# A change to a kernel

A Trainium2 kernel in raw Bass. Each change is traced through the code before it is run; then its result is given, and at the end why.

## The inputs

From the reference program:

~~~python
D_MODEL = 1024
BATCH = 1
SEQ = 512
DEPTH = 2
DEC_BATCH = 8
DEC_SEQ = 1
PAST_LEN = 4096
PAGE_SIZE = 128
N_MEM = 256
E_SSM = D_MODEL // 2
SSM_GROUP = 16
N_SSM_GROUPS = E_SSM // SSM_GROUP
SSM_STATE = 64
DT_MIN = 1e-3
DT_MAX = 1e-1
E_CONV = D_MODEL // 2
CONV_WIDTH = 31
E_XATT = D_MODEL // 2
N_XHEADS = 4
XHEAD_DIM = E_XATT // N_XHEADS
EPS = 1e-6
IN_SIZES = (E_SSM, E_SSM, 2 * E_CONV, E_CONV, E_XATT, E_XATT, D_MODEL, D_MODEL, D_MODEL)
IN_TOTAL = int(sum(IN_SIZES))
IN_SPLITS = [int(v) for v in np.cumsum(IN_SIZES)[:-1]]
kernel_name = "s5_conformer_memxattn_gated_hybrid_step"
~~~

The reference program's inputs, by name, type and shape:

~~~text
x_prompt: float32 [1, 512, 1024]
x_sample: float32 [8, 1, 1024]
mem_prompt: float32 [1, 256, 1024]
state_ssm_re: float32 [2, 8, 32, 64]
state_ssm_im: float32 [2, 8, 32, 64]
state_conv: float32 [2, 8, 30, 512]
cache_mem_k: float32 [2, 8, 256, 4, 128]
cache_mem_v: float32 [2, 8, 256, 4, 128]
norm_g: float32 [2, 1024]
w_in: float32 [2, 1024, 6656]
ssm_a_re: float32 [2, 32, 64]
ssm_a_im: float32 [2, 32, 64]
ssm_log_dt: float32 [2, 32]
ssm_b_re: float32 [2, 32, 64, 16]
ssm_b_im: float32 [2, 32, 64, 16]
ssm_c_re: float32 [2, 32, 16, 64]
ssm_c_im: float32 [2, 32, 16, 64]
ssm_d: float32 [2, 512]
w_glu: float32 [2, 512, 512]
b_glu: float32 [2, 512]
w_br_ssm: float32 [2, 512, 1024]
conv_w: float32 [2, 31, 512]
conv_b: float32 [2, 512]
conv_ln_g: float32 [2, 512]
conv_ln_b: float32 [2, 512]
w_br_conv: float32 [2, 512, 1024]
mem_norm_g: float32 [2, 1024]
w_k: float32 [2, 1024, 512]
w_v: float32 [2, 1024, 512]
w_br_xatt: float32 [2, 512, 1024]
w_out: float32 [2, 1024, 1024]
final_norm_g: float32 [1024]
~~~

## The kernel

This version passes the check below. Parts that the changes do not touch are left out, as marked.

~~~python
from contextlib import ExitStack
import concourse.bass as bass
from concourse import mybir
F32 = mybir.dt.float32
F32R = mybir.dt.float32r
ALU = mybir.AluOpType
ACT = mybir.ActivationFunctionType
AX = mybir.AxisListType
P = 128
D = 1024
SEQ = 512
LAYERS = 2
NB = 8
MEM = 256
KT = D // P
E = 512
ET = E // P
HEADS = 4
G, H, S = 32, 16, 64
Q = G // 2
QH = Q // 2
T = 8
C = SEQ // T
TAPS = 31
HC = 4 * C + 4
EPS = 1e-6
SCALE = P ** -0.5
XC = NB + 1 + C
UC = NB + C + NB
YC = NB + C
# ... lines 31 to 39 left out
    def run(self, ins):
        self.n += 1
        ins.then_inc(self.sem, 1)
        self.eng.wait_ge(self.sem, self.n)
# ... lines 44 to 46 left out
def build(nc, x_prompt, x_sample, mem_prompt, state_ssm_re, state_ssm_im, state_conv, cache_mem_k,
# ... lines 48 to 52 left out
    def sb(name, shape, dt=F32):
        return ctx.enter_context(nc.sbuf_tensor(name, shape, dt))
    def sem(name):
        return ctx.enter_context(nc.semaphore(name))
    with ctx:
# ... lines 58 to 63 left out
        wd_at = nc.sbuf_base
        w_dir = sb("w_dir", [P, 2, 12 * P])
        q = sb("q", [P, ET, 2, HC])
# ... lines 67 to 75 stand in the diff
        stat = sb("stat", [P, 64])
        s0 = sb("s0", [P, 2, NB, Q])
        sn = sb("sn", [P, 2, NB, Q])
# ... lines 79 to 91 left out
        def at(base, off, limit, name, shape, dt=F32):
            n = 1
            for d in shape[1:]:
                n *= d
            assert off + n <= limit, (name, off + n, limit)
            return nc.alloc_sbuf_tensor_at(name, shape, dt, offset=base + 4 * off)
        def zr(name, off, shape):
            return at(z_at, off, 12 * 2 * HC, name, shape)
        def ur(name, off, shape):
            return at(u_at, off, ET * 2 * HC, name, shape)
        def rr(name, off, shape):
            return at(r_at, off, rlen, name, shape)
# ... lines 104 to 107 left out
        vx = at(v_at, 0, 10**6, "vx", [P, ET, 16, C + 4])
        u = ur("u", 0, [P, ET, 2, HC])
        prow = ur("prow", 0, [88, P])
# ... lines 111 to 134 stand in the diff
        oxs = rr("oxs", 7168, [32, E])
        pT = rr("pT", 9216, [P, HEADS, 2, SEQ])
        sq = rr("sq", 9216, [P, 4, 2, HC])
# ... lines 138 to 148 stand in the diff
        cv = at(v_at, 0, 10**6, "cv", [P, ET, 2, 2, 2 * (C + 4) * 2])
        cs = rr("cs", 8320, [P, ET, NB, TAPS])
        cst = rr("cst", 9312, [P, NB, TAPS])
# ... lines 152 to 158 stand in the diff
        nss = rr("nss", 12144, [NB, E])
        tj = rr("tj", 11624, [P, 2, HC])
# ... lines 161 to 163 left out
        acc_ps = [ctx.enter_context(nc.psum_tensor(f"acc{i}", [P, 2, 512], F32)) for i in range(2)]
        mp = ctx.enter_context(nc.psum_tensor("mp", [P, 4, 512], F32))
        u_dram = nc.dram_tensor("u_scratch", (E, 2, HC), F32).ap()
        y_dram = nc.dram_tensor("y_scratch", (E, 2, HC), F32).ap()
        k_dram = nc.dram_tensor("k_scratch", (G, H, T * H), F32).ap()
# ... lines 169 to 173 left out
        layer_left = {e: sem(f"layer_left_{e}") for e in ("sp", "pe", "act")}
# ... lines 175 to 179 left out
        sm = {n: sem(n) for n in """
            x_in mem_in consts x_tr x_ev mem_sq mem_var mem_rt mem_nrm mem_tr mem_ev mem_out fin_sq fin_used
            fin_var fin_rt fin_y fin_tr fin_ev fin_out0 fin_out1 fin_out2 fin_out3 fin_out_s""".split()}
        entered = {e: sem(f"entered_{e}") for e in ("sp", "pe")}
        per = """
# ... lines 185 to 192 stand in the diff
            st_in=32 st_tr=1 st_ev=1 vs_tr=2 vs_ev=1 vo_out=48 acc_done=4 mean_done=1
            cent_done=4 lsq_done=4 lsq_used=1 lvar_done=1 lrstd_done=1 ln_done=4 ln_silu=4 br_b_done=4
# ... lines 195 to 198 left out
        acc_ready, acc_free, d_loaded = ([sm[f"{n}{i}"] for i in range(2)] for n in ("acc_ready", "acc_free", "d_loaded"))
        def wait(eng, l, name, value):
            eng.wait_ge(sm[name], l * per[name] + value)
# ... lines 202 to 220 left out
        def _(sp):
            xp = x_prompt[0].rearrange("(c i s) d -> s c i d", s=2, i=4)
            for s in range(2):
                sp.dma_start(xrow[s * C:(s + 1) * C, :, :], xp[s]).then_inc(sm["x_in"], 16)
# ... lines 225 to 229 left out
            def ring_load(src, slot, n):
                sp.wait_ge(w_staged_free, n + 1)
                sp.dma_start(w_st[:, slot, :].rearrange("p (k c) -> p k c", c=P), src).then_inc(w_loaded[slot], 16)
            with sp.Fori(0, LAYERS) as l:
# ... lines 234 to 238 left out
                def section(name, pairs, cols, first=0, src=win):
                    sp.sem_inc(entered["sp"], 1)
                    with sp.Fori(first, first + pairs) as it:
                        for k, col in enumerate(cols):
                            ring_load(src[:, :, bass.ds(col(it), P)], k, l * UNITS + unit[name] + it * 2 + k)
                def straight(c0):
                    return [lambda it, k=k: (it * 2 + k) * P + c0 for k in range(2)]
# ... lines 246 to 254 left out
                        (56, 8, mem_norm_g[l].rearrange("(k p) -> k p", p=P)),
                        (80, 8, final_norm_g.rearrange("(k p) -> k p", p=P)))
# ... lines 257 to 263 stand in the diff
                        if i - 2 == 3:
                            wait(sp, l, "acc_ready0", 1)
                        else:
                            wait(sp, l, "kv_used", i - 1 - (i > 5))
                    sp.dma_start(w_dir[:, i % 2, 0:2 * E].rearrange("p (k c) -> p k c", c=E),
                                 src[:, 2 * (i % 4):2 * (i % 4) + 2, :]).then_inc(d_loaded[i % 2], 16)
                kv_load(0)
                kv_load(1)
                for ri, src in enumerate((ssm_c_re, ssm_c_im)):
                    for half in range(2):
                        for e in range(2):
                            cv = src[l].rearrange("(f q e) h p -> f e q h p", e=2, f=2)[half, e]
                            sp.dma_start(crow[:, ri, half, e * S:(e + 1) * S], cv).then_inc(sm["c_in"], 16)
                for ri, src in enumerate((ssm_b_re, ssm_b_im)):
                    bv = src[l].rearrange("(q e) p h -> e p q h", e=2)
                    for e in range(2):
                        sp.dma_start(bT[e * S:(e + 1) * S, ri, :, :], bv[e]).then_inc(sm["b_in"], 16)
                for ri, src in enumerate((state_ssm_re, state_ssm_im)):
                    sp.dma_start(srow[:, ri, :], src[l].rearrange("b (q e) p -> (b q) (e p)", e=2)).then_inc(sm["s_in"], 16)
                for i in range(2, 8):
                    kv_load(i)
                section("q", 1, straight(5 * E), first=1)
                wait(sp, l, "kv_ev", 2)
# ... lines 287 to 313 stand in the diff
                Ug = U[:, :, :, :].rearrange("p q e c -> p (q e) c")
                for t in range(T):
                    sp.dma_start(Ug[t * H:(t + 1) * H, :, NB:NB + C], ug[:, :, t // 4, (t % 4) * C:(t % 4 + 1) * C]).then_inc(sm["U_in"], 16)
                for a in range(2):
                    sp.dma_start(Ug[0:H, :, 4 * a:4 * a + 4], ug[:, :, a, 4 * C:HC]).then_inc(sm["U_in"], 16)
# ... lines 319 to 326 stand in the diff
                    else:
                        wait(sp, l, "y_done", 1)
# ... lines 329 to 335 stand in the diff
                section("zb", 1, straight(4 * E))
                sp.dma_start(conv_s[l, :, 0:TAPS - 2, :], state_conv[l, :, 1:TAPS - 1, :]).then_inc(sm["vo_out"], 16)
# ... lines 338 to 342 left out
                for t in range(T):
                    sp.dma_start(yg[:, :, t // 4, (t % 4) * C:(t % 4 + 1) * C], Ug[t * H:(t + 1) * H, :, NB:YC]).then_inc(sm["y_out"], 16)
                for a in range(2):
                    sp.dma_start(yg[:, :, a, 4 * C:HC], Ug[0:H, :, 4 * a:4 * a + 4]).then_inc(sm["y_out"], 16)
# ... lines 347 to 354 left out
                def branch_load(it, jj):
                    wait(sp, l, "acc_ready1", it * 6 + use["gates"] // 2 - 1 + jj)
                    sp.sem_inc(entered["sp"], 1)
# ... lines 358 to 391 left out
                sp.sem_inc(entered["sp"], 1)
# ... lines 393 to 442 left out
        def _(pe):
            def transpose(out, in_, n):
                return pe.transpose(out, in_, ident[0:n, 0:n])
# ... lines 446 to 467 left out
            with pe.Fori(0, LAYERS) as l:
                pe.drain().then_inc(layer_left["pe"], 1)
                pe.wait_ge(layer_go, l + 1)
                def split_product(pair, use_n, slot, n, hi, lo):
                    pe.wait_ge(w_staged_free, n + 3)
                    wait(pe, l, f"acc_free{pair}", use_n + 1)
# ... lines 474 to 479 left out
                def in_section(name, first, pairs):
                    pe.sem_inc(entered["pe"], 1)
                    with pe.Fori(first, first + pairs) as it:
                        for k in range(2):
                            split_product(k, it + use[name] // 2, k, l * UNITS + unit[name] + it * 2 + k, h_hi, h_lo)
# ... lines 485 to 489 left out
                wait(pe, l, "dt_wide", 1)
                wait(pe, l, "p_in", 16 * 11)
# ... lines 492 to 498 stand in the diff
                last.then_inc(sm["par_tr"], 1)
                wait(pe, l, "var_done", 1)
# ... lines 501 to 505 left out
                for i in range(8):
                    wait(pe, l, f"d_loaded{i % 2}", 16 * (i // 2 + 1))
                    if i % 4 == 0:
                        wait(pe, l, f"acc_free{i // 4}", 1)
# ... lines 510 to 526 left out
                in_section("q", 0, 2)
                def scores(i):
                    if i < 2:
# ... lines 530 to 535 stand in the diff
                        last = pe.matmul(mp[:, 2 * (i % 2) + hd // 2, (hd % 2) * MEM:(hd % 2 + 1) * MEM],
                                         q[:, hd, i // 2, (i % 2) * P:(i % 2 + 1) * P], kT[:, hd, :], start=True, stop=True)
                    last.then_inc(sm["sc_done"], 1)
                def turn_probabilities(i):
                    wait(pe, l, "p_norm", i + 1)
                    for hd in range(HEADS):
                        for m in range(2):
                            j = 2 * hd + m
                            last = transpose(mp[:, 2 * (i % 2) + j // 4, (j % 4) * P:(j % 4 + 1) * P],
# ... lines 545 to 550 stand in the diff
                turn_probabilities(1)
# ... lines 552 to 556 left out
                for hd in range(HEADS):
                    wait(pe, l, "pT_ev", 3 if hd < 2 else 4)
                    if hd == 0:
                        wait(pe, l, "pT_ev", 4)
# ... lines 561 to 583 stand in the diff
                    last = transpose(mp[:, 3, m * 32:(m + 1) * 32], ps[:, m * P:(m + 1) * P], 32)
# ... lines 585 to 593 stand in the diff
                pe.sem_inc(entered["pe"], 1)
                for hd in range(HEADS):
                    last = transpose(mp[:, 3, hd * 32:(hd + 1) * 32], oxs[:, hd * P:(hd + 1) * P], 32)
                last.then_inc(sm["oxT_tr"], 1)
                def state_inputs(f):
                    wait(pe, l, "wt_done", f + 1)
                    wait(pe, l, *(("k_free", 1), ("y_ev", 4))[f])
                    for ri in range(2):
                        for r in range(QH):
                            j = ri * QH + r
                            last = transpose(mp[:, j // 4, (j % 4) * P:(j % 4 + 1) * P], wt[:, ri, r, :], P)
                    last.then_inc(sm["w_tr"], 1)
# ... lines 606 to 627 stand in the diff
                    wait(pe, l, "x_done", f + 1)
                    wait(pe, l, *(("s_free", 1), ("k_free", 2))[f])
                    for e in range(2):
                        for r in range(QH):
                            out = mp[:, 2 * e + r // 4, (r % 4) * YC:(r % 4 + 1) * YC]
                            pe.matmul(out, Mt[:, 2 * r + e, :], U[:, f * QH + r, e, 0:YC], start=True, stop=False)
                            for ri in range(2):
# ... lines 635 to 641 stand in the diff
                outputs(0)
# ... lines 643 to 730 left out
        def _(act):
            steps = Steps(act, act_steps)
            act.wait_ge(sm["mem_in"], 16)
            for m in range(2):
                steps.run(act.activation(memn0[:, 0:4, :].rearrange("p k m -> p (k m)"), mrow[:, m, :], ACT.Square,
                                         accum_out=stat[:, m:m + 1]))
# ... lines 737 to 751 left out
            with act.Fori(0, LAYERS) as l:
# ... lines 753 to 757 left out
                def section(name, first, pairs, evac, bump=None):
                    with act.Fori(first, first + pairs) as it:
                        for k in range(2):
                            wait(act, l, f"acc_ready{k}", it + use[name] // 2 + 1)
                            high(k, l * (UNITS // 2) + unit[name] // 2 + it + 2)
                            evac(it, k)
# ... lines 764 to 775 left out
                act.activation(tiny[:, 0, :], vec[:, 64:80], ACT.Exp).then_inc(sm["dt_exp"], 1)
# ... lines 777 to 780 left out
                act.copy(ktok[:, :, :], acc_ps[0][:, :, :]).then_inc(sm["kv_ev"], 1)
                wait(act, l, "kv_ev", 1)
                act.sem_inc(acc_free[0], 1)
                wait(act, l, "acc_ready1", 1)
                act.copy(vtok[:, :, :], acc_ps[1][:, :, :]).then_inc(sm["kv_ev"], 1)
                wait(act, l, "kv_ev", 2)
                act.sem_inc(acc_free[1], 1)
                wait(act, l, "kT_tr", 1)
                act.copy(kT[:, :, :].rearrange("p h m -> p (h m)"), mp[:, 2:4, :].rearrange("p b c -> p (b c)")).then_inc(sm["kT_ev"], 1)
                def tile(ap, i):
                    return ap[:, bass.ds(i, 1), :, :].rearrange("p i a c -> p (i a) c")
                def to_q(it, k):
                    act.copy(tile(q, it * 2 + k), acc_ps[k][:, :, 0:HC]).then_inc(acc_free[k], 1)
                section("q", 0, 2, to_q)
                wait(act, l, "acc_free1", use["u"] // 2 + 1)
                act.sem_inc(sm["q_ev"], 4)
                def exps(i):
                    wait(act, l, "nb_done", i + 1)
                    if i >= 2:
                        wait(act, l, "pT_tr", i - 1)
                    for hd in range(HEADS):
                        last = act.activation(pr[:, i % 2, hd, :], mp[:, 2 * (i % 2) + hd // 2, (hd % 2) * MEM:(hd % 2 + 1) * MEM],
                                              ACT.Exp, bias=stat[:, 16 + 4 * i + hd:17 + 4 * i + hd], scale=SCALE,
                                              accum_out=stat[:, 32 + 4 * i + hd:33 + 4 * i + hd])
                    last.then_inc(sm["exp_done"], 1)
                def keep_probabilities(i):
                    wait(act, l, "pT_tr", i + 1)
# ... lines 808 to 813 stand in the diff
                wait(act, l, "par_ev", 1)
                def to_u(it, k):
                    act.copy(tile(u, it * 2 + k), acc_ps[k][:, :, 0:HC]).then_inc(acc_free[k], 1)
# ... lines 817 to 823 left out
                def to_v(i):
# ... lines 825 to 828 left out
                    act.activation(sg[:, i % 2, :, :], acc_ps[0][:, :, 0:HC], ACT.Sigmoid).then_inc(sm["val_ev"], 1)
                    wait(act, l, "val_ev", 2 * i + 1)
                    act.sem_inc(acc_free[0], 1)
# ... lines 832 to 835 left out
                    act.copy(v_s[:, i, :].rearrange("p (a c) -> p a c", a=2), acc_ps[1][:, :, 4 * C:HC]).then_inc(sm["val_ev"], 1)
                    wait(act, l, "val_ev", 2 * i + 2)
                    act.sem_inc(acc_free[1], 1)
                to_v(0)
                to_v(1)
                keep_probabilities(2)
# ... lines 842 to 862 stand in the diff
                        for b in range(2):
# ... lines 864 to 875 stand in the diff
                section("za", 0, 2, to_z(0))
                gelu_outputs(1)
                section("zb", 0, 1, to_z(1))
# ... lines 879 to 886 left out
                for i in range(ET):
                    wait(act, l, f"acc_ready{i % 2}", use["glu"] // 2 + i // 2 + 1)
                    wait(act, l, "sg_free", 4 + i + 1)
                    act.activation(sg[:, i % 2, :, :], acc_ps[i % 2][:, :, 0:HC], ACT.Sigmoid,
                                   bias=vec[:, 16 + i:17 + i]).then_inc(sm["glu_sg"], 1)
                    wait(act, l, "glu_sg", i + 1)
                    act.sem_inc(acc_free[i % 2], 1)
                for i in range(ET):
                    wait(act, l, "ln_done", i + 1)
                    act.activation(acc(i), acc(i), ACT.Silu, bias=vec[:, 28 + i:29 + i]).then_inc(sm["ln_silu"], 1)
                with act.Fori(0, 4) as it:
                    for m in range(6):
# ... lines 899 to 901 left out
                        act.activation(sg[:, m % 2, :, :], acc_ps[0][:, :, 0:HC], ACT.Sigmoid).then_inc(sm["gate_sg"], 1)
                        wait(act, l, "gate_sg", it * 6 + m + 1)
                        act.sem_inc(acc_free[0], 1)
# ... lines 905 to 915 left out
            for i in range(4):
# ... lines 917 to 919 left out
                act.copy(yrow[:, i % 2, :], mp[:, 2 * (i % 2):2 * (i % 2) + 2, :].rearrange("p b c -> p (b c)")).then_inc(sm["fin_ev"], 1)
            act.wait_ge(sm["fin_tr"], 5)
            act.copy(ysr[:, :], mp[0:NB, 0:2, :].rearrange("p b c -> p (b c)")).then_inc(sm["fin_ev"], 1)
        @block.vector
        def _(dve):
            steps = Steps(dve, dve_steps)
            run = steps.run
            def tt(out, a, b, op):
                run(dve.tensor_tensor(out, a, b, op))
# ... lines 929 to 941 left out
            ts(stat[:, 6:8], stat[:, 0:2], 1.0 / D, EPS, ALU.mult, ALU.add)
            dve.reciprocal(stat[:, 4:6], stat[:, 6:8]).then_inc(sm["mem_var"], 1)
            dve.wait_ge(sm["mem_rt"], 1)
# ... lines 945 to 950 stand in the diff
            dve.sem_inc(sm["sg_free"], 2)
            with dve.Fori(0, LAYERS) as l:
# ... lines 953 to 957 left out
                dve.tensor_copy(prow[64:80, :].rearrange("q (e p) -> q e p", e=2),
                                dtrow[64:80, :].unsqueeze(2).to_broadcast([16, 2, S])).then_inc(sm["dt_wide"], 1)
                wait(dve, l, "sq_used", KT)
                ts(rs[:, :, :], mp[:, 0:2, 0:HC], 1.0 / D, EPS, ALU.mult, ALU.add)
                dve.reciprocal(rs[:, :, :], rs[:, :, :]).then_inc(sm["var_done"], 1)
# ... lines 963 to 969 stand in the diff
                for k in range(KT):
# ... lines 971 to 1028 left out
                def scores_max(i):
# ... lines 1030 to 1033 left out
                    dve.sem_inc(sm["nb_done"], 1)
                def probabilities(i):
                    wait(dve, l, "exp_done", i + 1)
# ... lines 1037 to 1058 stand in the diff
                probabilities(3)
                def input_matrices(f):
                    if f:
                        wait(dve, l, "w_tr", 1)
                    qs = slice(f * QH, (f + 1) * QH)
# ... lines 1064 to 1066 left out
                    ta = t1[:, 0:QH * T * H].rearrange("p (q s h) -> p q s h", q=QH, h=H)
# ... lines 1068 to 1075 left out
                def output_matrices(f):
                    if f:
                        wait(dve, l, "y_done", 1)
                    qs = slice(f * QH, (f + 1) * QH)
                    p = [pw[:, i, qs, :].unsqueeze(3).to_broadcast([P, QH, T + 1, H]) for i in range(2)]
                    c = [cT[:, i, qs, :].unsqueeze(2).to_broadcast([P, QH, T + 1, H]) for i in range(2)]
                    ta = t1[:, :].rearrange("p (q s h) -> p q s h", q=QH, h=H)
# ... lines 1083 to 1092 left out
                def convolution(i):
                    wait(dve, l, "v_done", i + 1)
                    run(dve.tensor_copy(v_last[:, i, :].rearrange("p (c t) -> p c t", t=T), vx[:, i, 8:16, C:C + 4].rearrange("p t c -> p c t")))
                    run(dve.memset(vx[:, i, :, 0:4], 0.0))
                    run(dve.tensor_copy(vx[:, i, 0:8, 4:], vx[:, i, 8:16, 3:3 + C]))
                    o = cacc[:, i % 2, :, :]
                    for k in range(TAPS):
                        src = vx[:, i, 8 - k % 8:16 - k % 8, 4 - k // 8:4 - k // 8 + C]
                        w = taps[:, i, TAPS - 1 - k:TAPS - k]
                        if k == 0:
                            ts(o, src, w, vec[:, 20 + i:21 + i], ALU.mult, ALU.add)
                        else:
# ... lines 1105 to 1122 stand in the diff
                        run(dve.tensor_copy(pm[:, m, :, :].rearrange("p b c -> p (b c)")[:, hd:hd + 7 * 36 + 1:36],
                                            mp[:, 3, m * 32 + hd:(m + 1) * 32:HEADS]))
                dve.sem_inc(sm["pm_ev"], 1)
# ... lines 1126 to 1136 left out
                def take_inputs(f):
                    wait(dve, l, "s_done", f + 1)
# ... lines 1139 to 1148 stand in the diff
                def scan(f):
                    qs = slice(f * QH, (f + 1) * QH)
                    def level(k, first, n):
                        d = 1 << k
                        dst = X[:, :, :, NB + 1 + first:XC:2 * d]
                        src = X[:, :, :, NB + 1 + first - d:XC - d:2 * d]
                        m = 2 * QH * n
                        ta = t1[:, 0:m].rearrange("p (a q n) -> p a q n", a=2, n=n)
# ... lines 1157 to 1173 left out
                    a = [pw[:, i, qs, 1:2].to_broadcast([P, QH, NB]) for i in range(2)]
                    ta = t1[:, 0:QH * NB].rearrange("p (q b) -> p q b", b=NB)
                    for i, (x, y, op) in enumerate(((0, 1, ALU.subtract), (1, 0, ALU.add))):
# ... lines 1177 to 1194 stand in the diff
                take_inputs(0)
                scan(0)
# ... lines 1197 to 1314 left out
~~~

## The check

Each version is built for the chip and then run in the instruction-level simulator with its race detector on. The run must end, and the outputs must be finite and agree with the reference within bounds. A version can fail by a data race, a semaphore race, a deadlock, NaN or inf, wrong values, a read of memory that it has not written, or a refusal by the build. The simulator fills memory that was never written with NaN and refuses most reads of bytes that still belong to an earlier tile.

## Change 1, to the kernel above

~~~diff
--- before.py
+++ after.py
@@ -67,9 +67,10 @@
         sg = sb("sg", [P, 2, 2, HC])
         ident = sb("ident", [P, P])
         ones = sb("ones", [P, P])
+        eye2 = sb("eye2", [2 * H, H])
         vec = sb("vec", [P, 88])
         cw = sb("cw", [P, TAPS * ET])
-        dcol = sb("dcol", [H, G])
+        dcol = sb("dcol", [2 * H, Q])
         pw = sb("pw", [P, 2, Q, T + 1])
         lv = sb("lv", [P, 6, 2, Q])
         tiny = sb("tiny", [P, 12, Q])
@@ -111,24 +112,27 @@
         cwrow = ur("cwrow", 128, [TAPS * ET, P])
         crow = ur("crow", 256, [P, 2, 2, P])
         srow = ur("srow", 768, [P, 2, P])
-        drow = ur("drow", 1024, [G, H])
+        drow = ur("drow", 1024, [Q, 2 * H])
         dtrow = ur("dtrow", 1040, [80, 2])
         bT = zr("bT", 0, [P, 2, Q, H])
-        bb = zr("bb", 512, [P, 2, Q, H])
-        cT = zr("cT", 1024, [P, 2, Q, H])
-        wt = zr("wt", 1536, [P, 2, QH, T * H])
+        bd = zr("bd", 0, [P, 2, Q, 2, H])
+        bb = zr("bb", 1024, [P, 2, Q, H])
+        cT = zr("cT", 1536, [P, 2, Q, H])
+        wt = zr("wt", 2048, [P, 2, QH, T * H])
         xrow = rr("xrow", 0, [P, 4, D])
         mrow = rr("mrow", 4096, [P, 2, D])
         xsrow = rr("xsrow", 6144, [NB, D])
         memn0 = rr("memn0", 7168, [P, KT, MEM])
         memn = rr("memn", 0, [P, KT, MEM])
         memg = rr("memg", 2048, [P, KT, MEM])
-        kb = rr("kb", 0, [P, 2, 2, E])
-        kbT = rr("kbT", 2048, [P, HEADS, MEM])
-        qm = rr("qm", 3072, [P, NB * HEADS, 32])
+        kb = rr("kb", 0, [P, 4, 2, E])
         ktok = rr("ktok", 4096, [P, 2, E])
         ps = rr("ps", 4096, [32, MEM])
-        pm = zr("pm", 3584, [P, 2, NB, 32])
+        pm = zr("pm", 5216, [P, 2, NB, 32])
+        qrow = zr("qrow", 4608, [NB, E])
+        qs = zr("qs", 5120, [P, HEADS, NB])
+        qk = zr("qk", 5152, [P, 2, E])
+        sK = zr("sK", 6176, [P, 2, NB * HEADS])
         vtok = rr("vtok", 5120, [P, 2, E])
         kT = rr("kT", 6144, [P, HEADS, MEM])
         pr = rr("pr", 7168, [P, 2, HEADS, MEM])
@@ -138,11 +142,10 @@
         ht = rr("ht", 9216 + 2080, [P, 2, 2, HC])
         rs = rr("rs", 9216 + 3120, [P, 2, HC])
         U = rr("U", 0, [P, Q, 2, UC])
-        wl = rr("wl", 2560, [P, 2, QH, P])
+        wl = rr("wl", 2560, [P, QH, 2, 2 * S])
         V = rr("V", 4608, [P, 2, QH, T + 1, H])
         Mt = rr("Mt", 6912, [P, G // 2, T * H])
-        X = rr("X", 8960, [P, 2, QH, XC])
-        ss = rr("ss", 10128, [P, 2, QH, NB])
+        X = rr("X", 8960, [P, 2, QH, XC + NB])
         t1 = rr("t1", 10256, [P, QH * (T + 1) * H])
         t2 = rr("t2", 11408, [P, QH * (T + 1) * H])
         br = rr("br", 0, [P, 3, ET, 2, HC])
@@ -152,7 +155,7 @@
         crw = rr("crw", 9560, [120, 2, E])
         lst = rr("lst", 11624, [P, 2, HC])
         mj = rr("mj", 12144, [P, 2, HC])
-        kt = at(wd_at, 0, 24 * P, "kt", [H, G // 2, T * H])
+        kt = at(wd_at, 0, 24 * P, "kt", [2 * H, QH, T * H])
         cacc = at(wd_at, 16 * P, 24 * P, "cacc", [P, 2, T, C])
         so = rr("so", 12664, [P, 4, P])
         nst = rr("nst", 11624, [32, E])
@@ -185,8 +188,8 @@
             dt_in=16 dt_wide=1 p_in=176 c_in=128 b_in=64 s_in=32 mg_in=16 sq_done=8 sq_used=8 var_done=1
             rstd_done=1 ht_done=8 hhi_done=8 h_done=1 par_tr=1 par_ev=1 s0_tr=1 s0_ev=1 memg_done=1
             kv_used=6 kv_ev=2 kT_tr=1 kT_ev=1 kv_out=32 q_ev=4 dt_exp=1 sin_arg=1 par_act=1 sc_done=4
-            nb_done=4 exp_done=4 p_norm=4 pT_tr=4 pT_ev=4 pv_done=1 pv_ev=1 kb_in0=128 kb_in1=128 kbT_tr=8
-            kbT_ev=8 qm_done=1 scs_done=8 nbs_done=1 exps_done=1 ps_norm=1 psT_tr=1 pm_ev=1 pvs_done=8
+            nb_done=4 exp_done=4 p_norm=4 pT_tr=4 pT_ev=4 pv_done=1 pv_ev=1 kb_in0=64 kb_in1=64 kb_in2=64 kb_in3=64
+            qs_done=1 qrow_tr=1 qrow_ev=1 bc_done=8 kq_done=8 scs_done=1 nbs_done=1 exps_done=1 ps_norm=1 psT_tr=1 pm_ev=1 pvs_done=8
             oxs_ev=1 oxT_tr=1 ox_done=1 u_ev=4 u_out=16 U_clear=1 U_in=192 val_ev=8 v_done=4 v_last_done=1
             wt_done=2 w_tr=2 wl_ev=2 s_done=2 s_free=2 V_done=2 k_done=2 k_free=2 k_ev=2 k_out=32 m_clear=1
             m_in=256 x_done=2 y_done=2 y_ev=8 y_out=160 y_in=16 sn_done=1 sfin_tr=1 sfin_ev=1 sfin_out=64
@@ -257,7 +260,7 @@
                 for r0, n, src in rows:
                     sp.dma_start(prow[r0:r0 + n, :], src).then_inc(sm["p_in"], 16)
                 sp.dma_start(cwrow[:, :], conv_w[l].rearrange("k (i c) -> (k i) c", c=P)).then_inc(sm["p_in"], 16)
-                sp.dma_start(drow[:, :], ssm_d[l].rearrange("(g h) -> g h", h=H)).then_inc(sm["p_in"], 16)
+                sp.dma_start(drow[:, :], ssm_d[l].rearrange("(q x) -> q x", x=2 * H)).then_inc(sm["p_in"], 16)
                 def kv_load(i):
                     src = (w_k, w_v)[i // 4][l].rearrange("(k p) c -> p k c", p=P)
                     if i >= 2:
@@ -287,27 +290,27 @@
                 sp.dma_start(mem_k_p[l, 0].rearrange("(m p) h d -> p m (h d)", p=P), ktok[:, :, :]).then_inc(sm["kv_out"], 16)
                 sp.dma_start(mem_v_p[l, 0].rearrange("(m p) h d -> p m (h d)", p=P), vtok[:, :, :]).then_inc(sm["kv_out"], 16)
                 section("u", 2, straight(0))
-                def cache_load(i, cache, b):
-                    sp.dma_start(kb[:, b % 2, :, :], cache[l, b].rearrange("(m p) h d -> p m (h d)", p=P)).then_inc(sm[f"kb_in{i % 2}"], 16)
+                def cache_load(cache, b):
+                    sp.dma_start(kb[:, b % 4, :, :], cache[l, b].rearrange("(m p) h d -> p m (h d)", p=P)).then_inc(sm[f"kb_in{b % 4}"], 16)
                 wait(sp, l, "acc_ready1", 1)
-                cache_load(0, cache_mem_k, 0)
-                cache_load(1, cache_mem_k, 1)
+                for b in range(4):
+                    cache_load(cache_mem_k, b)
                 v_cols = [lambda it: 3 * E + it * P, lambda it: 2 * E + it * P]
                 section("v", 2, v_cols)
                 wait(sp, l, "u_ev", 4)
                 sp.dma_start(u_dram.rearrange("(i p) a c -> p i (a c)", p=P), u[:, :, :, :].rearrange("p i a c -> p i (a c)")).then_inc(sm["u_out"], 16)
                 section("v", 1, v_cols, first=2)
-                for b in range(2, NB):
-                    wait(sp, l, "kbT_tr", b - 1)
-                    cache_load(b, cache_mem_k, b)
+                for b in range(4, NB):
+                    wait(sp, l, "kq_done", b - 3)
+                    cache_load(cache_mem_k, b)
                 section("v", 1, v_cols, first=3)
-                section("zx", 1, straight(6 * E))
-                for b in range(NB):
-                    if b < 2:
-                        wait(sp, l, "kbT_tr", NB - 1 + b)
-                    else:
-                        wait(sp, l, "pvs_done", b - 1)
-                    cache_load(b, cache_mem_v, b)
+                for b in range(4):
+                    wait(sp, l, "kq_done", b + 5)
+                    cache_load(cache_mem_v, b)
+                section("zx", 2, straight(6 * E))
+                for b in range(4, NB):
+                    wait(sp, l, "pvs_done", b - 3)
+                    cache_load(cache_mem_v, b)
                 wait(sp, l, "u_out", 16)
                 wait(sp, l, "U_clear", 1)
                 ug = u_dram.rearrange("(g h) a c -> h g a c", h=H)
@@ -319,8 +322,9 @@
                     sp.dma_start(Ug[7 * H:P, :, YC + 4 * a:YC + 4 * a + 4], ug[:, :, a, 4 * C:HC]).then_inc(sm["U_in"], 16)
                 def toeplitz(half):
                     wait(sp, l, "k_ev", half + 1)
-                    kg = k_dram[half * (G // 2):(half + 1) * (G // 2)].rearrange("g h x -> h g x")
-                    sp.dma_start(kg, kt[:, :, :]).then_inc(sm["k_out"], 16)
+                    kh = k_dram[half * (G // 2):(half + 1) * (G // 2)]
+                    kg = kh.rearrange("g h x -> h g x")
+                    sp.dma_start(kh.rearrange("(q e) h x -> (e h) q x", e=2), kt[:, :, :]).then_inc(sm["k_out"], 16)
                     wait(sp, l, "k_out", 16 * (half + 1))
                     if half == 0:
                         wait(sp, l, "m_clear", 1)
@@ -329,7 +333,6 @@
                     for s in range(T):
                         sp.dma_start(Mt[s * H:(s + 1) * H, :, s * H:], kg[:, :, 0:(T - s) * H]).then_inc(sm["m_in"], 16)
                 toeplitz(0)
-                section("zx", 1, straight(6 * E), first=1)
                 section("za", 1, straight(E))
                 toeplitz(1)
                 section("za", 1, straight(E), first=1)
@@ -492,7 +495,7 @@
                 wait(pe, l, "c_in", 16 * 8)
                 transpose(mp[:, 2, 0:88], prow[:, :], 88)
                 transpose(mp[:, 2, P:P + TAPS * ET], cwrow[:, :], TAPS * ET)
-                transpose(mp[0:H, 2, 256:256 + G], drow[:, :], G)
+                transpose(mp[0:2 * H, 2, 256:256 + Q], drow[:, :], Q)
                 for ri in range(2):
                     for f in range(2):
                         last = transpose(mp[:, 3, (2 * ri + f) * P:(2 * ri + f + 1) * P], crow[:, ri, f, :], P)
@@ -530,6 +533,9 @@
                         wait(pe, l, "q_ev", 4)
                         wait(pe, l, "kT_ev", 1)
                         wait(pe, l, "s0_ev", 1)
+                        if i:
+                            wait(pe, l, "qrow_ev", 1)
+                            pe.sem_inc(entered["pe"], 1)
                     else:
                         wait(pe, l, "pT_ev", i - 1)
                     for hd in range(HEADS):
@@ -545,6 +551,10 @@
                                              pr[:, i % 2, hd, m * P:(m + 1) * P], P)
                     last.then_inc(sm["pT_tr"], 1)
                 scores(0)
+                wait(pe, l, "qs_done", 1)
+                for hd in range(HEADS):
+                    last = transpose(mp[0:NB, 2, hd * P:(hd + 1) * P], qs[:, hd, :], P)
+                last.then_inc(sm["qrow_tr"], 1)
                 scores(1)
                 in_section("u", 0, 2)
                 turn_probabilities(0)
@@ -561,23 +571,23 @@
                     for m in range(2):
                         last = pe.matmul(mp[:, hd, :], vtok[:, m, hd * P:(hd + 1) * P], pT[:, hd, m, :], start=(m == 0), stop=(m == 1))
                 last.then_inc(sm["pv_done"], 1)
+                def spread(first):
+                    for b in range(first, first + 4):
+                        if b >= 4:
+                            wait(pe, l, "kq_done", b - 3)
+                        pe.matmul(mp[:, b % 4, :], ident[0:NB, b:b + 1].to_broadcast([NB, P]), qrow[:, :],
+                                  start=True, stop=True).then_inc(sm["bc_done"], 1)
                 wait(pe, l, "pv_ev", 1)
-                wait(pe, l, "qm_done", 1)
-                for b in range(NB):
-                    wait(pe, l, f"kb_in{b % 2}", 16 * (b // 2 + 1))
-                    if b:
-                        wait(pe, l, "kbT_ev", b)
-                    for hd in range(HEADS):
-                        for m in range(2):
-                            j = 2 * hd + m
-                            last = transpose(mp[:, j // 4, (j % 4) * P:(j % 4 + 1) * P], kb[:, b % 2, m, hd * P:(hd + 1) * P], P)
-                    last.then_inc(sm["kbT_tr"], 1)
-                    wait(pe, l, "kbT_ev", b + 1)
-                    for hd in range(HEADS):
-                        last = pe.matmul(mp[0:32, 2, 0:MEM], qm[:, b * HEADS + hd, :], kbT[:, hd, :],
-                                         start=(b == 0 and hd == 0), stop=(b == NB - 1 and hd == HEADS - 1))
-                    last.then_inc(sm["scs_done"], 1)
-                in_section("v", 2, 2)
+                pe.sem_inc(entered["pe"], 1)
+                spread(0)
+                in_section("v", 2, 1)
+                spread(4)
+                in_section("v", 3, 1)
+                wait(pe, l, "kq_done", NB)
+                for m in range(2):
+                    last = transpose(mp[0:32, 0, m * P:(m + 1) * P], sK[:, m, :], P)
+                last.then_inc(sm["scs_done"], 1)
+                in_section("zx", 0, 1)
                 wait(pe, l, "ps_norm", 1)
                 pe.sem_inc(entered["pe"], 1)
                 for m in range(2):
@@ -585,9 +595,9 @@
                 last.then_inc(sm["psT_tr"], 1)
                 wait(pe, l, "pm_ev", 1)
                 for b in range(NB):
-                    wait(pe, l, f"kb_in{b % 2}", 16 * (NB // 2 + b // 2 + 1))
+                    wait(pe, l, f"kb_in{b % 4}", 16 * (2 + b // 4 + 1))
                     for m in range(2):
-                        last = pe.matmul(mp[0:32, 2, :], pm[:, m, b, :], kb[:, b % 2, m, :],
+                        last = pe.matmul(mp[0:32, 2, :], pm[:, m, b, :], kb[:, b % 4, m, :],
                                          start=(b == 0 and m == 0), stop=(b == NB - 1 and m == 1))
                     last.then_inc(sm["pvs_done"], 1)
                 wait(pe, l, "oxs_ev", 1)
@@ -606,22 +616,20 @@
                     wait(pe, l, "wl_ev", f + 1)
                     wait(pe, l, "U_in", 16 * 12)
                     for e in range(2):
-                        for ri in range(2):
-                            for r in range(QH):
-                                last = pe.matmul(mp[e * S:(e + 1) * S, 2 * ri + r // 4, (r % 4) * YC:(r % 4 + 1) * YC],
-                                                 wl[:, ri, r, e * S:(e + 1) * S], U[:, f * QH + r, e, NB:UC], start=True, stop=True)
+                        for r in range(QH):
+                            last = pe.matmul(mp[:, 2 * e + r // 4, (r % 4) * YC:(r % 4 + 1) * YC],
+                                             wl[:, r, e, :], U[:, f * QH + r, e, NB:UC], start=True, stop=True)
                     last.then_inc(sm["s_done"], 1)
                 def lag_matrices(f):
                     wait(pe, l, "V_done", f + 1)
                     wait(pe, l, *(("ox_done", 1), ("s_free", 2))[f])
                     pe.sem_inc(entered["pe"], 1)
-                    for e in range(2):
-                        for r in range(QH):
-                            for ri in range(2):
-                                last = pe.matmul(mp[0:H, 2 * e + r // 4, (r % 4) * P:(r % 4 + 1) * P],
-                                                 bb[e * S:(e + 1) * S, ri, f * QH + r, :],
-                                                 V[e * S:(e + 1) * S, ri, r, 0:T, :].rearrange("p t h -> p (t h)"),
-                                                 start=(ri == 0), stop=(ri == 1))
+                    for r in range(QH):
+                        for ri in range(2):
+                            last = pe.matmul(mp[0:2 * H, r // 4, (r % 4) * P:(r % 4 + 1) * P],
+                                             bd[:, ri, f * QH + r, :, :].rearrange("p e h -> p (e h)"),
+                                             V[:, ri, r, 0:T, :].rearrange("p t h -> p (t h)"),
+                                             start=(ri == 0), stop=(ri == 1))
                     last.then_inc(sm["k_done"], 1)
                 def outputs(f):
                     wait(pe, l, "m_in", 128 * (f + 1))
@@ -635,7 +643,6 @@
                                 last = pe.matmul(out, V[e * S:(e + 1) * S, ri, r, 1:T + 1, :].rearrange("p t h -> p (t h)"),
                                                  X[e * S:(e + 1) * S, ri, r, 0:YC], start=False, stop=(ri == 1))
                     last.then_inc(sm["y_done"], 1)
-                in_section("zx", 0, 1)
                 lag_matrices(0)
                 state_inputs(0)
                 in_section("zx", 1, 1)
@@ -808,6 +815,8 @@
                     act.copy(pT[:, :, :, i * P:(i + 1) * P],
                              mp[:, 2 * (i % 2):2 * (i % 2) + 2, :].rearrange("p b (n c) -> p (b n) c", c=P)
                              .rearrange("p (h m) c -> p h m c", m=2)).then_inc(sm["pT_ev"], 1)
+                wait(act, l, "qrow_tr", 1)
+                act.copy(qrow[:, :], mp[0:NB, 2, :]).then_inc(sm["qrow_ev"], 1)
                 exps(0)
                 exps(1)
                 wait(act, l, "s0_ev", 1)
@@ -842,21 +851,24 @@
                 keep_probabilities(3)
                 wait(act, l, "pv_done", 1)
                 act.copy(g3(q), mp[:, :, :].rearrange("p h (a c) -> p h a c", a=2)).then_inc(sm["pv_ev"], 1)
-                for b in range(NB):
-                    wait(act, l, "kbT_tr", b + 1)
-                    if b:
-                        wait(act, l, "scs_done", b)
-                    act.copy(kbT[:, :, :].rearrange("p h m -> p (h m)"), mp[:, 0:2, :].rearrange("p b c -> p (b c)")).then_inc(sm["kbT_ev"], 1)
-                wait(act, l, "nbs_done", 1)
-                act.activation(ps[:, :], mp[0:32, 2, 0:MEM], ACT.Exp, bias=stat[0:32, 48:49], scale=SCALE,
-                               accum_out=stat[0:32, 49:50]).then_inc(sm["exps_done"], 1)
                 to_v(2)
                 to_v(3)
+                wait(act, l, "nbs_done", 1)
+                act.activation(ps[:, :], mp[0:32, 0, 0:MEM], ACT.Exp, bias=stat[0:32, 48:49], scale=SCALE,
+                               accum_out=stat[0:32, 49:50]).then_inc(sm["exps_done"], 1)
+                def to_z(x):
+                    def evac(it, k):
+                        act.activation(tile(z[:, x, :, :, :], it * 2 + k), acc_ps[k][:, :, 0:HC], ACT.Silu).then_inc(acc_free[k], 1)
+                    return evac
+                section("zx", 0, 1, to_z(2))
                 wait(act, l, "pvs_done", NB)
                 act.copy(oxs[:, :], mp[0:32, 2, :]).then_inc(sm["oxs_ev"], 1)
                 def turned_inputs(f):
                     wait(act, l, "w_tr", f + 1)
-                    act.copy(wl[:, :, :, :].rearrange("p a q s -> p (a q s)"), mp[:, :, :].rearrange("p b c -> p (b c)")).then_inc(sm["wl_ev"], 1)
+                    for ri in range(2):
+                        last = act.copy(wl[:, :, :, ri * S:(ri + 1) * S].rearrange("p q e s -> p (q e) s"),
+                                        mp[:, 2 * ri:2 * ri + 2, :].rearrange("p b (x s) -> p (b x) s", s=S))
+                    last.then_inc(sm["wl_ev"], 1)
                 def gelu_outputs(f):
                     wait(act, l, "y_done", f + 1)
                     for e in range(2):
@@ -864,12 +876,8 @@
                             act.activation(U[:, f * QH + 4 * b:f * QH + 4 * b + 4, e, 0:YC],
                                            mp[:, 2 * e + b, 0:4 * YC].rearrange("p (q c) -> p q c", c=YC),
                                            ACT.Gelu_apprx_tanh).then_inc(sm["y_ev"], 1)
-                def to_z(x):
-                    def evac(it, k):
-                        act.activation(tile(z[:, x, :, :, :], it * 2 + k), acc_ps[k][:, :, 0:HC], ACT.Silu).then_inc(acc_free[k], 1)
-                    return evac
                 turned_inputs(0)
-                section("zx", 0, 2, to_z(2))
+                section("zx", 1, 1, to_z(2))
                 gelu_outputs(0)
                 turned_inputs(1)
                 wait(act, l, "k_free", 2)
@@ -945,6 +953,8 @@
             for m in range(2):
                 dve.tensor_scalar(mrow[:, m, :], mrow[:, m, :], stat[:, 2 + m:3 + m], None, ALU.mult).then_inc(sm["mem_nrm"], 1)
             dve.wait_ge(sm["mem_nrm"], 2)
+            dve.wait_ge(sm["consts"], 3)
+            tt(eye2[:, :], ident[0:2 * H, 0:H], ident[0:2 * H, H:2 * H], ALU.add)
             steps.clear()
             for i in range(2):
                 dve.sem_inc(acc_free[i], 1)
@@ -963,7 +973,7 @@
                 wait(dve, l, "par_tr", 1)
                 run(dve.tensor_copy(vec[:, :], mp[:, 2, 0:88]))
                 run(dve.tensor_copy(cw[:, :], mp[:, 2, P:P + TAPS * ET]))
-                run(dve.tensor_copy(dcol[:, :], mp[0:H, 2, 256:256 + G]))
+                run(dve.tensor_copy(dcol[:, :], mp[0:2 * H, 2, 256:256 + Q]))
                 dve.tensor_copy(cT[:, :, :, :].rearrange("p a q h -> p (a q h)"), mp[:, 3, :]).then_inc(sm["par_ev"], 1)
                 wait(dve, l, "par_ev", 1)
                 wait(dve, l, "mg_in", 16)
@@ -1037,22 +1047,21 @@
                     run(dve.reciprocal(stat[:, 52:56], stat[:, 32 + 4 * i:36 + 4 * i]))
                     tt(pr[:, i % 2, :, :], pr[:, i % 2, :, :], stat[:, 52:56].unsqueeze(2).to_broadcast([P, HEADS, MEM]), ALU.mult)
                     dve.sem_inc(sm["p_norm"], 1)
+                wait(dve, l, "q_ev", 4)
+                run(dve.tensor_copy(qs[:, :, :].rearrange("p h (a b) -> p h a b", a=2), q[:, :, :, 4 * C:HC]))
+                dve.sem_inc(sm["qs_done"], 1)
                 scores_max(0)
                 scores_max(1)
                 probabilities(0)
                 probabilities(1)
-                run(dve.memset(qm[:, :, :], 0.0))
-                run(dve.memset(pm[:, :, :, :], 0.0))
-                for a in range(2):
-                    run(dve.tensor_copy(qm[:, :, :].rearrange("p r c -> p (r c)")[:, a * 16 * 33:a * 16 * 33 + 15 * 33 + 1:33]
-                                        .rearrange("p (b h) -> p b h", h=HEADS),
-                                        q[:, :, a, 4 * C:HC].rearrange("p h b -> p b h")))
-                dve.sem_inc(sm["qm_done"], 1)
                 wait(dve, l, "b_in", 64)
                 bc = [tiny[:, 9 + i, :].unsqueeze(2).to_broadcast([P, Q, H]) for i in range(2)]
                 wtmp = wt[:, :, :, :].rearrange("p a q s -> p (a q s)")
                 ta, tb = (wtmp[:, i * 256:(i + 1) * 256].rearrange("p (q h) -> p q h", h=H) for i in range(2))
                 cmul(bb[:, 0, :, :], bb[:, 1, :, :], bT[:, 0, :, :], bT[:, 1, :, :], bc[0], bc[1], ta, tb)
+                run(dve.memset(bd[:, :, :, :, :], 0.0))
+                for e in range(2):
+                    run(dve.tensor_copy(bd[e * S:(e + 1) * S, :, :, e, :], bb[e * S:(e + 1) * S, :, :, :]))
                 scores_max(2)
                 scores_max(3)
                 probabilities(2)
@@ -1105,18 +1114,25 @@
                             stt(o, src, w, o, ALU.mult, ALU.add)
                     run(dve.tensor_copy(cv[:, i, 0, :, 0:4 * C], o.rearrange("p (a b) c -> p a (b c)", a=2)))
                 convolution(0)
-                wait(dve, l, "pv_done", 1)
+                for b in range(NB):
+                    wait(dve, l, f"kb_in{b % 4}", 16 * (b // 4 + 1))
+                    wait(dve, l, "bc_done", b + 1)
+                    tt(qk[:, :, :], kb[:, b % 4, :, :], mp[:, b % 4, :].unsqueeze(1).to_broadcast([P, 2, E]), ALU.mult)
+                    run(dve.tensor_reduce(sK[:, :, b * HEADS:(b + 1) * HEADS], qk[:, :, :].rearrange("p m (h d) -> p m h d", h=HEADS),
+                                          op=ALU.add, axis=AX.X))
+                    dve.sem_inc(sm["kq_done"], 1)
                 input_matrices(0)
                 wait(dve, l, "kv_out", 32)
                 output_matrices(0)
-                convolution(1)
-                wait(dve, l, "scs_done", NB)
-                run(dve.tensor_reduce(stat[0:32, 50:51], mp[0:32, 2, 0:MEM], op=ALU.max, axis=AX.X))
+                run(dve.memset(pm[:, :, :, :], 0.0))
+                wait(dve, l, "scs_done", 1)
+                run(dve.tensor_reduce(stat[0:32, 50:51], mp[0:32, 0, 0:MEM], op=ALU.max, axis=AX.X))
                 run(dve.tensor_scalar(stat[0:32, 48:49], stat[0:32, 50:51], -SCALE, None, ALU.mult))
                 dve.sem_inc(sm["nbs_done"], 1)
                 wait(dve, l, "exps_done", 1)
                 run(dve.reciprocal(stat[0:32, 51:52], stat[0:32, 49:50]))
                 dve.tensor_scalar(ps[:, :], ps[:, :], stat[0:32, 51:52], None, ALU.mult).then_inc(sm["ps_norm"], 1)
+                convolution(1)
                 wait(dve, l, "psT_tr", 1)
                 for m in range(2):
                     for hd in range(HEADS):
@@ -1139,10 +1155,10 @@
                     if f:
                         wait(dve, l, "y_done", 1)
                     qs = slice(f * QH, (f + 1) * QH)
-                    for ri in range(2):
-                        src = mp[:, 2 * ri:2 * ri + 2, 0:4 * YC].rearrange("p b (q c) -> p b q c", c=YC)
-                        run(dve.tensor_copy(X[:, ri, :, NB + 1:].rearrange("p (b q) c -> p b q c", q=4), src[:, :, :, 0:C]))
-                        run(dve.tensor_copy(ss[:, ri, :, :].rearrange("p (b q) c -> p b q c", q=4), src[:, :, :, C:]))
+                    for e in range(2):
+                        for ri in range(2):
+                            run(dve.tensor_copy(X[e * S:(e + 1) * S, ri, :, NB + 1:].rearrange("p (b q) c -> p b q c", q=4),
+                                                mp[ri * S:(ri + 1) * S, 2 * e:2 * e + 2, 0:4 * YC].rearrange("p b (q c) -> p b q c", c=YC)))
                     dve.sem_inc(sm["s_free"], 1)
                     run(dve.memset(X[:, :, :, NB], 0.0))
                     run(dve.tensor_copy(X[:, :, :, 0:NB], s0[:, :, :, qs].rearrange("p a b q -> p a q b")))
@@ -1177,18 +1193,16 @@
                         tt(o[i], s[x], a[0], ALU.mult)
                         tt(ta, s[y], a[1], ALU.mult)
                         tt(o[i], o[i], ta, op)
-                        tt(o[i], o[i], ss[:, i, :, :], ALU.add)
+                        tt(o[i], o[i], X[:, i, :, XC:], ALU.add)
                 def keep_lags(f):
                     wait(dve, l, "k_done", f + 1)
                     if f:
                         wait(dve, l, "k_out", 16)
-                    kv = kt[:, :, :].rearrange("h (q e) x -> h e q x", e=2)
-                    for e in range(2):
-                        run(dve.tensor_copy(kv[:, e], mp[0:H, 2 * e:2 * e + 2, :].rearrange("h b (q x) -> h (b q) x", x=P)))
+                    run(dve.tensor_copy(kt[:, :, :].rearrange("h q x -> h (q x)"), mp[0:2 * H, 0:2, :].rearrange("h b x -> h (b x)")))
                     dve.sem_inc(sm["k_free"], 1)
-                    ta = t1[0:H, 0:256].rearrange("h (g x) -> h g x", x=H)
-                    tt(ta, ident[0:H, 0:H].unsqueeze(1).to_broadcast([H, G // 2, H]),
-                       dcol[:, f * (G // 2):(f + 1) * (G // 2)].unsqueeze(2).to_broadcast([H, G // 2, H]), ALU.mult)
+                    ta = t1[0:2 * H, 0:QH * H].rearrange("h (q x) -> h q x", x=H)
+                    tt(ta, eye2[:, :].unsqueeze(1).to_broadcast([2 * H, QH, H]),
+                       dcol[:, f * QH:(f + 1) * QH].unsqueeze(2).to_broadcast([2 * H, QH, H]), ALU.mult)
                     tt(kt[:, :, 0:H], kt[:, :, 0:H], ta, ALU.add)
                     dve.sem_inc(sm["k_ev"], 1)
                 keep_lags(0)
~~~

### Trace

1. Hunks in order.
 - SBUF: adds eye2 [32,16]; dcol becomes [32,16].
 - drow becomes [16,32]; z-region tiles move: bd 0..1024, bb 1024..1536, cT 1536..2048, wt 2048..4096, qrow 4608..5120, qs 5120..5152, qk 5152..6176, pm 5216..5728, sK 6176..6240. kb grows to 4 slots (0..4096 of r); kbT and qm go.
 - wl is re-laid, X gains NB columns, ss goes, kt becomes [32,8,128].
 - Semaphore counts: kb_in0..3=64, qs_done, qrow_tr, qrow_ev, bc_done=8, kq_done=8, scs_done=1.
 - SP: drow load, cache loads on a four-slot ring, zx hoisted to one section of 2 pairs, toeplitz store.
 - PE: drow transpose, qs transposes into bank 2, spread broadcasts, sK transposes into bank 0, zx pair 0 earlier, state_inputs and lag_matrices reshaped.
 - ACT: qrow copy, new order of to_v, exp, zx; wl evacuation by halves.
 - DVE: eye2, qs copy, bd build, score products, pm memset moved, take_inputs, keep_lags.

2. Sizes. HC = 4*64+4 = 260, so z holds 12*2*260 = 6240 words. sK ends at 6176 + 2*32 = 6240: it fits exactly. X is [P,2,8,XC+NB], with XC = 8+1+64 = 73, so 81 columns and 1296 words: 8960+1296 = 10256, where t1 starts. kt is 8*128 = 1024 words, inside 24*128 = 3072. wl is 8*2*128 = 2048, ending at 4608 = V. drow occupies 1024..1056 while dtrow starts at 1040. Is that a collision?

3. drow = ur("drow", 1024, [Q, 2*H]) covers partitions 0..15, words 1024..1055. dtrow [80,2] covers words 1040..1041 and is used on partitions 64:80 (`dtrow[64:80, :]`). The visible uses therefore touch disjoint partitions. The DMA that fills dtrow is left out, but its visible reader uses rows 64:80 of an 80-row tile, so the load is of those rows. prow rows likewise are words 0..127. Closed by the row slice.

4. drow transpose: input [16,32], `transpose(mp[0:2 * H, 2, 256:256 + Q], drow, Q)` gives [32,16] with ident[0:16,0:16]. Values D[q, e*16+h] go to dcol[(e,h), q]. p_in count is unchanged at 11 DMAs. Preceding columns end at 128+124 = 252, below 256.

5. eye2 reads ident[0:32,0:16] + ident[0:32,16:32]: row h gives column h, row 16+h gives column h. Right. It waits consts >= 3; consts producers are left out. ident is read by PE under its own wait, also left out. The tt runs before `steps.clear()`, so the Steps count is consumed in the ordinary way. The count 3 cannot be checked in the printed lines.

6. q scores path. DVE waits q_ev 4 and copies q[:, :, :, 4C:HC], shape [P,4,2,4], into qs [P,4,8]: batch b = 4a+j. Both shapes agree. PE waits qs_done, transposes qs[:,hd,:] (128x8) to mp[0:8,2,hd*128..]: bank 2, 512 words. Is bank 2 free? scores(0) writes banks 0,1; bank 2 was last kT evacuation (mp[:,2:4]); scores(0) waits kT_ev 1, and s0_ev. ACT then copies to qrow (qrow_ev), and scores(1), which writes banks 2,3, waits qrow_ev. Does DVE wait on PE in a cycle? DVE does qs before scores_max(0), PE does scores(0) first without DVE's qs: no cycle. ACT waits qrow_tr before exps(0): fine.

7. Do z words 4608..6240 have earlier tenants? z is written by act in za, zb and zx, and read at the layer's end; the next layer's first writer is bT at SP, whose gate is omitted but lies before. ACT's qrow and DVE's qs follow q projections, well after layer start. Does some other z tenant live there, say h? "12 * 2 * HC" is z itself; lines 104 to 134 partly omitted, yet visible zr tiles are those listed.

8. zx now comes earlier: does `section("zx", 0, 1, to_z(2))` write over live tenants? z[:, 2] starts at 2*ET*2*HC = 2*2080 = 4160, and tile(it*2+k) is 520 words: pair 0 writes i = 0,1, words 4160..5200. Live there: qrow 4608..5120, qs 5120..5152, qk 5152..6176. ACT has waited nbs_done, which DVE raises after scs_done, after all kq_done; qk last read by the reduction of b=7 precedes it through run waits. qrow's last PE read is spread b=7, whose bc_done 8 DVE awaited. pm at 5216 is above 5200, live until pvs_done: clear. wt ends 4096 < 4160. Pair 1 writes 5200..6240, covering pm, and comes after ACT's `wait(act, l, "pvs_done", NB)`. sK was read by PE before scs_done. Pair 0 closes with 16 words to spare.

9. za writes z[:,0..] words 0..2079, over bd and bb and cT; zb 2080..4159 over wt. In the full order, za follows gelu_outputs(0), turned_inputs(1) and `wait(act, l, "k_free", 2)`. k_free 2 comes after k_done 2, the last read of bd by lag_matrices(1). cT (1536..2048) is read by output_matrices(1), before V_done 2, which PE awaits in lag_matrices(1): closed by k_free 2. wt at 2048..4096: za's last tile is 1560..2080, so words 2048..2080 hold wt. wt is last read by PE transposes state_inputs(1), w_tr 2, awaited in turned_inputs(1). Closed.

10. bd versus bT: bd 0..1024 overwrites bT 0..512. cmul reads bT into bb at 1024..1536 using wtmp at 2048.., and run waits; then the memset of bd. b_in DMA completed earlier (64). bb writes: does output cmul overlap inputs? No. In layer 2 SP loads bT again over z after layer gates. cT at 1536 written by par_ev copy earlier, not overlapped by bd or bb. bd copies: bd[e*64.., :, :, e, :] from bb of the same partitions, start 0 and 64; two free dims plus H. Shapes [64,2,16,16]. Closed.

11. kb: r words 0..4096, four slots of 1024. Earlier kb ended 2048, kbT ended 3072, qm ended 4096. Tenants in r below 4096 at load time: memn 0..2048 and memg 2048..4096. memg is the stationary source of K and V products. SP waits `acc_ready1` 1, meaning all eight K/V products finished, before loading. So memg is no longer read. memn is setup data read by DVE to make memg each layer, but at layer 2? memn at 0..2048 was already overwritten by kb before, so a reload must be in omitted lines (mem_out, mg_in hint at DRAM). memg_done precedes PE's reads. acc_ready1 is program-ordered after pair-0 products, and matmuls complete in order.

12. Ring of keys: load b (4..7) waits kq_done b-3 = 1..4, freeing slot b%4. Values: slot b waits kq_done b+5 = 5..8; values 4..7 wait pvs_done 1..4. Counts: per slot, keys 2 loads and values 2: 64 per layer. DVE waits 16*(b//4+1) = 16, 32; PE waits 16*(2+b//4+1) = 48, 64. Each next load on a slot waits on a consumer of the former: DVE awaited the slot's kb_in before kq_done. No mixed completion.

13. U. SP loads U (0..16*2*UC = 32*80 = 2560) after u_out and U_clear. U_clear is a DVE memset within r words 0..2560, over kb slots 0..2. Where is it? In lines 1126-1136, omitted, after pm_ev; previously kb was 0..2048 and the clear presumably waits pvs_done NB. wl at 2560..4608 now overlaps kb slots 2,3 (2048..4096): wl is written by ACT after `pvs_done` NB and w_tr. Closed. The old wait for pvs_done also covered old slots, whatever its line, since last b was in slot 1.

 V starts 4608..6912, over ktok's tail, ps (4096..4352) not, vtok, kT. output_matrices(0) writes V after kv_out 32. vtok reads by PE ended pv_done; DVE formerly waited pv_done before input_matrices(0); that line is removed. Does bc_done replace it? PE raises bc_done after pv_ev, itself after pv_done. DVE awaits bc_done 1..8 first. Closed. kT and pr: V's end 6912 lies in kT (6144..7168), read by scores, also before. t1 at 10256 overlaps pT (9216..13312), read by the PV product, before; and convolution(0) precedes, using cacc in w_dir, as before.

14. Is mem qk/pm overlap ordered? pm memset (5216..5728) is after the DVE loop, qk dead. Formerly pm was cleared early; the pm copies write the diagonal after psT_tr. Good.

15. PSUM banks for spread: b writes bank b%4 whole, stationary ident[0:8,b:b+1] broadcast [8,128] with step 0, moving qrow [8,512], K=8. out[p,n] = qrow[b,n]. pv_ev awaited frees all four banks. Is a step-0 stationary operand legal? A fp32 load takes an element step within the partition; the FWL range -1023 to 1024 includes zero and concerns non-fp32. No rule forbids it. qrow written by ACT, qrow_ev awaited at scores(1). b >= 4 waits kq_done b-3 for the bank.

 Bank reads: DVE reads bank b%4 with PE writing others at the same time: distinct banks. tt has one PSUM input, kb in SBUF. Shape: mp[:,b,:] unsqueezed to [P,2,512]. Reduction: qk as [P,2,4,128] to [P,2,4]. Good.

16. Exactness: qrow passes an fp32 identity transpose and matmul by ones: no rounding concern visible.

17. Deadlock in section order. PE order: spread(0), v pair 2, spread(4), v pair 3, sK transposes, zx 0, ps transposes. Here in_section("v",2,1) signature is (name, first, pairs): the old `in_section("v", 2, 2)` means first 2, two pairs. SP order: v (0,1), u_out, v 2, key loads 4..7 (needs kq_done 1..4), v 3, value loads (kq 5..8), zx both. spread(4) b=4 waits kq_done 1, reached from spread(0) and keys 0..3. kq 5..8 need keys 4..7, loaded after kq 1..4: no need of v 3. Ring prefetch: v 3 comes after those loads; PE reaches it afterwards. u_out waits u_ev 4, produced before. DVE reaches kq after convolution(0), which needs v_done 1, from to_v(0), v pair 0. PE runs v 0 before spread. Good.

18. `entered` counts: SP gives section increments and PE its own. SP sections: u, v, v, v, zx, za...; one SP increment fewer (zx merged), with v, zx counts. PE adds: scores(1)'s +1, before spread +1, v split (+1). PE removes the late zx 0 but adds the earlier one. Who waits on entered? No printed line waits on it.

19. ACT order: pv_ev, to_v(2), to_v(3), nbs_done, exp, zx 0, pvs_done. PE's v 2 needs acc_free from to_v(1): done. to_v(2) needs sg_free, raised when an sg half is consumed; sg has 2 slots, so to_v(2) needs the consumption of val 0. The consumer may be another engine (v_done). If DVE makes v in convolution(i) … convolution waits `v_done`, so someone else, presumably GpSimd, makes it.

 to_v(3) then needs val 1 consumed, independent of convolution(1) unless the vx write does. vx holds all four i. nbs_done needs DVE only: scs_done from PE after v 3, which needs acc_free from to_v(2): ACT gives it before nbs_done. Fine. DVE before scs_done: input_matrices(0), output_matrices(0), no PE need. convolution(1) later: v_done 2. Good.

20. ps: bank 0 [0:32,0:256]. sK [P,2,32], transposed sK[:,m,:] gives [32,128] at m*128: rows b*4+hd, memory m*128+p. kb's m p order matches. PE writes bank 0 after kq_done 8. DVE max reads bank 0, ACT reads after nbs_done. Next PE mp writes: bank 3 ps transposes, bank 2 pvs; ps_norm ordered. The ps tile at 4096..4352 of r: ktok reuse formerly gated by DVE's `kv_out` 32 before scs wait; still `wait(dve, l, "kv_out", 32)` precedes nbs_done. Good. Kb slots end at 4096: clear.

21. zx pair 0 PE happens before ps_norm: acc pairs freed by to_v(3); ACT evacuates after exp. Pair uses use["zx"] relative order: u, v, zx, as units order in SP; zx before za both before and after. Unit order unchanged. w staging by the third `high` on ACT (section: high(k, ... + it + 2)) and the to_v internal high are omitted; unit sequence v then zx preserved.

22. state_inputs: stationary wl[:, r, e, :], 128 columns (ri, s); K=128; output [128, 72] with UC-NB = 72 = YC; 4*72 = 288 < 512. wl meaning: wt transposed gives [(s h) rows, (e,p) columns] at j=ri*8+r. mp[:,2ri:2ri+2] view: (b, x, s) with x = (r%4)*2+e, so order (b x) = r*2+e. wl[:, :, :, ri*64..] "(q e) s" the same. Right. `"p q e s -> p (q e) s"` merges steps 256,128: legal. Last copy alone increments; the first copy on the same queue ends earlier? ACT is strict FIFO, and the race detector's treatment of the earlier copy's completion is the same as `exps`, where four activations precede one increment.

23. take_inputs: out partitions e*64 from in partitions ri*64, start quadrants 0 or 2; one PSUM input: legal. Output X columns 9..80, 72 columns; src 72 columns. Columns XC=73..80 hold sample parts, 8. scan's level slices end at XC and XC-d, so tail excluded. s_free follows. Matmul rows were [re|im] for bank pair e. Right. Does the pre-existing memset or X user take X[..., NB+1:]? Outputs reads X[..., 0:YC] = 72 columns. Omitted scan lines 1157-1173 could address `X`; unseen.

24. lag_matrices: bd [128, (e h)=32] against V [128, 128], giving rows (e,h): sum over partitions of the e half only. Output mp[0:32, r//4, (r%4)*128], accumulating pairs back to back, each region's start then stop. keep_lags copies mp[0:32,0:2,:] as r-major 8*128. bd zero blocks matter; V finite everywhere. V_done wait: bd was built by DVE long before. kt store: "(q e) h x -> (e h) q x" — can (e h) merge? Strides: e is 2048 (H*T*H = 16*128), h is 128; e step = 16*128 = H*128, so merge is uniform. DMA [32,8,128] shapes agree.

25. keep_lags skip: eye2 unsqueezed times dcol[:, f*8..]: kt[(e h), q, x<16] += D at x=h. t1[0:32,0:128]. Right. The k PSUM banks 0,1 only, previously four; state_inputs(0) writes mp after k_free 1: as before.

26. toeplitz order: kt tile overlays w_dir beside cacc at 2048; kt ends at 1024. convolution(1) moved later but still before keep_lags; cacc 2048..3072 disjoint.

27. Forecast: all printed lines close. The riskiest new access is the early zx write over 4160..5200 beside pm at 5216, closed by nbs_done after kq_done 8; next is SP/PE section order. Unseen are consts and any `entered` waits, whose count could deadlock. The forecast is a pass.

Verdict before the run: it passes the check (chance of passing: 77 in 100).

### Result

The version passed the check.

## Why change 1 passed

A near version deadlocked:

~~~text
DeadlockException: Deadlock detected!
simulate(): machine quiescent with 12 timeline(s) still parked — deadlock:
  Core 0: PE waits for PL, PL waits for ACT, ACT waits for PE.
  The program has branches, so an instruction said to be still to come may never run.
  Core 0: PE is stuck at I-2503 (RegisterAlu, just before kernel.py:480): w_staged_free (Sem102) is 20 and must be >= 21. PL I-1080 (TensorTensor, kernel.py:417) adds 1 on each pass of its loop, and PL is stuck in that loop at I-1249; 23 more instructions would add to it.
[cut]
~~~

From that version to this one:

~~~diff
--- before.py
+++ after.py
@@ -129,5 +129,5 @@
         ktok = rr("ktok", 4096, [P, 2, E])
         ps = rr("ps", 4096, [32, MEM])
-        pm = zr("pm", 4096, [P, 2, NB, 32])
+        pm = zr("pm", 5216, [P, 2, NB, 32])
         qrow = zr("qrow", 4608, [NB, E])
         qs = zr("qs", 5120, [P, HEADS, NB])
@@ -861,6 +861,5 @@
                         act.activation(tile(z[:, x, :, :, :], it * 2 + k), acc_ps[k][:, :, 0:HC], ACT.Silu).then_inc(acc_free[k], 1)
                     return evac
-                def zx_section(first):
-                    section("zx", first, 1, to_z(2))
+                section("zx", 0, 1, to_z(2))
                 wait(act, l, "pvs_done", NB)
                 act.copy(oxs[:, :], mp[0:32, 2, :]).then_inc(sm["oxs_ev"], 1)
@@ -1064,5 +1063,4 @@
                 for e in range(2):
                     run(dve.tensor_copy(bd[e * S:(e + 1) * S, :, :, e, :], bb[e * S:(e + 1) * S, :, :, :]))
-                run(dve.memset(pm[:, :, :, :], 0.0))
                 scores_max(2)
                 scores_max(3)
@@ -1127,4 +1125,5 @@
                 wait(dve, l, "kv_out", 32)
                 output_matrices(0)
+                run(dve.memset(pm[:, :, :, :], 0.0))
                 wait(dve, l, "scs_done", 1)
                 run(dve.tensor_reduce(stat[0:32, 50:51], mp[0:32, 0, 0:MEM], op=ALU.max, axis=AX.X))
~~~

The most breakable place is zx pair 0, which PE now computes early: `in_section("zx", 0, 1)` stands before `wait(pe, l, "ps_norm", 1)`. ACT must match it with `section("zx", 0, 1, to_z(2))`, which calls `high` and increments `acc_free` for each `k`. This version has that call before `wait(act, l, "pvs_done", NB)`.

The near version only defined `zx_section`. The diff removes no call of it, and the passing version has no such name, so ACT never evacuated pair 0. The message shows the ring: PE short of `w_staged_free` (20, needs 21), PL waiting for ACT, ACT for PE. Since PE waits for `n + 3`, n is 18. If units follow SP's order (q 4, u 4, v 8), that is zx pair 1, so ACT likely stood in `section("zx", 1, 1, to_z(2))`. The skipped `high` calls likely held PL; that code is not printed. Pair 1 would also lack the skipped `acc_free` increments.

The call needed pm moved. Pair 0 writes words 4160 to 5200 of z; the near pm held 4096 to 4608 until `pvs_done`. At 5216 pm clears pair 0 but lies inside qk (5152 to 6176), so its memset follows the score products. That overlap without the move was not run.

The deciding rule comes from the code: each product pair needs its evacuation.

On a chip. No chip run of this version is shown, and a pass in the simulator leaves that open.

The trace in hindsight. The forecast was right. Step 21 decided it: "ACT evacuates after exp" names the call whose absence hung the near version. Step 8 recounts correctly: 4160 to 5200 against pm at 5216, 16 words spare. Step 19 traces ACT's order.

Step 19 is false in "nbs_done needs DVE only": DVE raises it after `wait(dve, l, "scs_done", 1)`, and PE increments `scs_done`. The same step then supplies that dependence, so its conclusion stands.

Steps 3, 5, 11, 13, 18, 19, 21 and 23 rested partly on left-out lines: the dtrow load, `consts`, memn's reload, the `U_clear` place, any `entered` waits, the maker of v, `high`, and part of scan. Step 15 closed the zero-step operand on "No rule forbids it". The pass settles these for the checker only.

To carry over. When a product section is moved or split on the matmul engine, check that the evacuating engine actually calls the matching section, so every staging and accumulator count advances, and that the moved output overlaps no tile still live.
